# A change to a kernel

A Trainium2 kernel in Tile for eight cores. Each change is traced through the code before it is run; then its result is given, and at the end why.

## The inputs

From the reference program:

~~~python
D_MODEL = 2048
BATCH = 1
SEQ = 512
DEPTH = 1
GRID_W = 64
CTX_LEN = 256
N_MIXERS = 4
NORM_EPS = 1e-6
D_FF = 4 * D_MODEL
N_ADA = 6
FNO_GROUPS = 4
GMLP_CHUNK = 128
GMLP_HEADS = 16
GMLP_WIDTH = D_MODEL
DIFF_HEADS = 8
DIFF_HEAD_DIM = D_MODEL // DIFF_HEADS // 2
DIFF_BLOCK_Q = 128
ROPE_THETA = 10000.0
GLA_HEADS = 4
GLA_DK = D_MODEL // 2
GLA_DV = D_MODEL
GLA_DK_HEAD = GLA_DK // GLA_HEADS
GLA_DV_HEAD = GLA_DV // GLA_HEADS
GLA_GATE_RANK = 16
GLA_TAU = 16.0
GLA_CHUNK = 64
GLA_IN = 2 * GLA_DK + 2 * GLA_DV + 2 * GLA_GATE_RANK
kernel_name = 'hybrid_interleaved_fourier_gmlp_diffattn_gla_dit'
_drawn_inputs = setup_float32
def setup_float32(seed: int = 0) -> dict:
    key = jax.random.key(0)
    keys = iter(jax.random.split(key, 32))
    f32 = jnp.float32
    d = D_MODEL
    def nrm(shape, scale):
        return jax.random.normal(next(keys), shape, f32) * scale
    def gain(shape):
        return 1.0 + 0.05 * jax.random.normal(next(keys), shape, f32)
    n_a, n_b, n_c, n_d = (_layer_count(m) for m in range(N_MIXERS))
    return {
        'x': nrm((BATCH, SEQ, d), 1.0),
        'c': nrm((BATCH, d), 1.0),
        'ctx': nrm((BATCH, CTX_LEN, d), 1.0),
        'c_ctx': nrm((d,), 1.0),
        'w_ada': nrm((DEPTH, d, N_ADA * d), 0.5 * d ** -0.5),
        'b_ada': nrm((DEPTH, N_ADA * d), 0.02),
        'g_norm_mix': gain((DEPTH, d)),
        'g_norm_ffn': gain((DEPTH, d)),
        'w_ffn_in': nrm((DEPTH, d, D_FF), d ** -0.5),
        'w_ffn_out': nrm((DEPTH, D_FF, d), D_FF ** -0.5),
        'g_final': gain((d,)),
        'fno_w_out': nrm((n_a, d, d), d ** -0.5),
        'gmlp_w_in': nrm((n_b, d, 2 * GMLP_WIDTH), d ** -0.5),
        'gmlp_ln_g': gain((n_b, GMLP_WIDTH)),
        'gmlp_ln_b': nrm((n_b, GMLP_WIDTH), 0.02),
        'gmlp_w_s': nrm((n_b, GMLP_HEADS, GMLP_CHUNK, GMLP_CHUNK), GMLP_CHUNK ** -0.5),
        'gmlp_b_s': gain((n_b, GMLP_HEADS, GMLP_CHUNK)),
        'gmlp_w_out': nrm((n_b, GMLP_WIDTH, d), GMLP_WIDTH ** -0.5),
        'diff_w_in': nrm((n_c, d, 3 * d), d ** -0.5),
        'diff_lambda': nrm((n_c, 4, DIFF_HEAD_DIM), 0.1),
        'diff_subln_g': gain((n_c, 2 * DIFF_HEAD_DIM)),
        'diff_w_out': nrm((n_c, d, d), d ** -0.5),
        'gla_w_in': nrm((n_d, d, GLA_IN), d ** -0.5),
        'gla_w_gate_up': nrm((n_d, 2, GLA_GATE_RANK, GLA_DK), GLA_GATE_RANK ** -0.5),
        'gla_b_gate': nrm((n_d, 2, GLA_DK), 0.1),
        'gla_norm_g': gain((n_d, GLA_DV_HEAD)),
        'gla_w_out': nrm((n_d, GLA_DV, d), GLA_DV ** -0.5),
    }
def setup_float32(seed=0):
    import zlib
    import numpy as np
    out = dict(_drawn_inputs(seed))
    spreads = {}
    factors = {'g_norm_mix': 4.867, 'g_norm_ffn': 3.326}
    for name, (base, spread) in spreads.items():
        noise = np.random.default_rng([zlib.crc32(name.encode()), seed]).standard_normal(out[name].shape)
        drawn = base * np.exp(spread * noise) if base else spread * noise
        out[name] = jnp.asarray(drawn.astype(out[name].dtype))
    for name, factor in factors.items():
        out[name] = (out[name] * factor).astype(out[name].dtype)
    return out
def setup_inputs():
    return {k: jnp.asarray(v).astype(jnp.bfloat16) for k, v in setup_float32(0).items()}
~~~

## The kernel

This version passes the check below.

~~~python
import numpy as np
import ml_dtypes
import concourse.tile as tile
import concourse.bass as bass
from concourse import mybir
A8 = ("core_a", "core_b", "hbm")
BF = mybir.dt.bfloat16
F32 = mybir.dt.float32
ALU = mybir.AluOpType
ACTF = mybir.ActivationFunctionType
PSUM = bass.MemoryType.PSUM
N = 512
FW = 513
D = 2048
def input_shard_spec():
    return {
        "w_ffn_in": (None, None, A8),
        "w_ffn_out": (None, A8, None),
        "fno_w_out": (None, None, A8),
        "g_norm_mix": (None, A8),
        "g_norm_ffn": (None, A8),
        "g_final": (A8,),
    }
def _tables():
    s = 1.0 / np.sqrt(N)
    n = np.arange(N)[:, None].astype(np.float64)
    kc = np.arange(0, 257)[None, :]
    ks = np.arange(1, 257)[None, :]
    fn = np.concatenate([np.cos(2 * np.pi * ((n * kc) % N) / N), np.sin(2 * np.pi * ((n * ks) % N) / N)], axis=1) * s
    fn[:, 512] = 0.0
    fn = fn.reshape(4, 128, FW)[0:2].transpose(1, 0, 2).reshape(128, 2 * FW)
    wcol = np.ones((128, 1), np.float32)
    wcol[127] = 0.5
    return fn.astype(ml_dtypes.bfloat16), wcol
def kernel(tc, ins, outs):
    nc = tc.nc
    V, S, T, GP, SP = nc.vector, nc.scalar, nc.tensor, nc.gpsimd, nc.sync
    groups = [list(range(8))]
    fn_np, st_np = _tables()
    fn_d = nc.inline_tensor(fn_np, name="fn_tab")
    st_d = nc.inline_tensor(st_np, name="st_tab")
    pid = SP.partition_id()
    g512 = (pid // 2) * 512
    own = 256 * pid
    pidT = T.partition_id()
    hT = pidT % 2
    hV = V.partition_id() % 2
    hS = S.partition_id() % 2
    blkA = (pidT // 2) * 8 + 2 * (pidT % 2)
    blkB = (pidT // 2) * 8 + 2 * ((pidT + 1) % 2) + 4
    wada = ins["w_ada"][0].rearrange("(p j) (s c) -> p j s c", p=128, s=6)
    bada = ins["b_ada"][:, :].rearrange("o (s c) -> o s c", s=6)
    x2d = ins["x"][0]
    from contextlib import ExitStack
    with ExitStack() as st_:
        sb = st_.enter_context(tc.tile_pool(name="sb", bufs=1))
        ps = st_.enter_context(tc.tile_pool(name="ps", bufs=1, space=PSUM))
        hst = ExitStack()
        hd = hst.enter_context(tc.tile_pool(name="hd", bufs=1))
        def bank(i, shape, dt=F32, nm="acc"):
            return ps.tile(shape, dt, name=f"{nm}", tag=f"b{i}")
        wa1 = hd.tile([128, 16, 2, 256], BF, name="wa1")
        wga1 = hd.tile([128, 16, 256], BF, name="wga1")
        wsc2 = hd.tile([128, 16, 256], BF, name="wsc2")
        wf = hd.tile([128, 4, 4, 256], BF, name="wf")
        fn = hd.tile([128, 4, FW], BF, name="fn")
        stt = hd.tile([128, 1], F32, name="stt")
        xg = sb.tile([128, 4, N], BF, name="xg")
        gmix = hd.tile([1, 256], BF, name="gmix")
        gffn = hd.tile([1, 256], BF, name="gffn")
        c_sb = sb.tile([128, 16], BF, name="c_sb")
        em = sb.tile([128, 416], BF, name="em")
        brow = sb.tile([1, 6, 256], BF, name="brow")
        gfin = sb.tile([1, 256], BF, name="gfin")
        wsh2 = sb.tile([128, 16, 256], BF, name="wsh2", tag="w2")
        wi = sb.tile([128, 16, 1024], BF, name="wi")
        ident = em[:, 127:255]
        shiftm = em[:, 128:256]
        corner = em[:, 0:128]
        flip = em[:, 256:384]
        rsg = sb.tile([128, 8, 4], F32, name="rsg")
        adaC = sb.tile([128, 8, 4], BF, name="adaC")
        ag1A = sb.tile([128, 8, 257], BF, name="ag1A")
        ag1B = sb.tile([128, 8, 256], BF, name="ag1B")
        ag1e = sb.tile([8, 257], BF, name="ag1e")
        ssg = sb.tile([8, N], BF, name="ssg")
        h2g = [sb.tile([128, 8, N + 2], BF, name=f"h2g{j}") for j in range(2)]
        shg = sb.tile([128, 8, 2], BF, name="shg")
        rr = [sb.tile([128, 8, w], BF, name=f"rr{t}") for t, w in enumerate((256, 256, 256, 256))]
        yg = [sb.tile([128, 8, w], F32, name=f"yg{t}") for t, w in enumerate((129, 129, 129, 129))]
        shared = [rsg, adaC, ag1A, ag1B, ag1e, ssg, h2g[0], h2g[1], shg] + rr + yg
        with tc.collective(replica_groups=groups, shared_outs=[t[:] for t in shared], sems=22) as cc, \
                tc.manual_schedule():
            semi = iter(cc.sems)
            def after(d, i):
                tc.add_manual_dep(d.ins, i.ins.name, mybir.DependencyInfo(mybir.DependencyClass.Sync, mybir.DependencyReason.DATA), reason="order of loads")
            def bcast(out, in_, **kw):
                sem = next(semi)
                inc = cc.remote_dma_broadcast_einops(out, in_, remote_sem=sem, **kw)
                cc.wait_inc(sem, inc, acquire=[out])
            bulk = []
            def load(out, in_, gate=None, window=1 << 20):
                d = SP.dma_start(out=out, in_=in_)
                total = 0
                for prev, size in reversed(bulk):
                    total += size
                    if total >= window:
                        after(d, prev)
                        break
                if gate is not None:
                    after(d, gate)
                bulk.append((d, 2 * int(np.prod(out.shape))))
            wfv = ins["fno_w_out"][0].rearrange("(g t p) c -> p g t c", g=4, t=4)
            S.dma_start(out=c_sb[:], in_=ins["c"][0].rearrange("(p j) -> p j", p=128))
            S.dma_start(out=stt[:], in_=st_d[:, :])
            GP.dma_start(out=gmix[:], in_=ins["g_norm_mix"][:, :])
            GP.dma_start(out=gffn[:], in_=ins["g_norm_ffn"][:, :])
            GP.dma_start(out=gfin[:], in_=ins["g_final"][:].rearrange("(o c) -> o c", o=1))
            GP.dma_start(out=brow[:], in_=bada[:, :, bass.ds(256 * GP.partition_id(), 256)])
            load(fn[:, 0:2], fn_d[:, :].rearrange("p (t k) -> p t k", t=2))
            load(wf[:, 0], wfv[:, 0])
            load(wf[:, 1], wfv[:, 1])
            load(xg[:], x2d.rearrange("(t p) c -> p t c", p=128)[:, :, bass.ds(g512, N)])
            for g in range(2, 4):
                load(wf[:, g], wfv[:, g])
            for q in range(4):
                for s_i in range(2):
                    load(wa1[:, 4 * q:4 * q + 4, s_i], wada[:, 4 * q:4 * q + 4, s_i, bass.ds(own, 256)])
            def load_a2(w_t, s_i, q, n, **kw):
                load(w_t[:, 4 * q:4 * q + 4 * n], wada[:, 4 * q:4 * q + 4 * n, s_i, bass.ds(own, 256)], **kw)
            load_a2(wsc2, 4, 0, 2)
            load_a2(wsc2, 4, 2, 2)
            dmy = sb.tile([128, N], BF, name="dmy")
            V.memset(dmy[:], 0.0)
            epsc = sb.tile([128, 1], F32, name="epsc")
            GP.memset(epsc[:], 1e-6)
            sgn = hd.tile([128, FW], BF, name="sgn")
            V.memset(sgn[:], 1.0)
            V.memset(sgn[:, 1:FW:2], -1.0)
            for t in range(2):
                V.tensor_tensor(fn[:, 2 + t], fn[:, t], sgn[:], ALU.mult)
            ones128 = hd.tile([128, 128], BF, name="ones128")
            GP.memset(ones128[:], 1.0)
            GP.memset(em[:], 0.0)
            GP.affine_select(out=ident, in_=ones128[:], pattern=[[-1, 128]], compare_op=ALU.is_equal, fill=0.0, base=0, channel_multiplier=1)
            GP.affine_select(out=flip, in_=ones128[:], pattern=[[1, 128]], compare_op=ALU.is_equal, fill=0.0, base=-127, channel_multiplier=1)
            for g in range(4):
                GP.memset(em[:, 384 + 10 * g:385 + 10 * g], float(1 / np.sqrt(N)))
            one = sb.tile([1, 1], BF, name="one")
            GP.memset(one[:], 1.0)
            onesr = sb.tile([1, 128], BF, name="onesr")
            GP.memset(onesr[:], 1.0)
            onesc = sb.tile([128, 1], BF, name="onesc")
            GP.memset(onesc[:], 1.0)
            ones8 = sb.tile([8, 128], BF, name="ones8")
            GP.memset(ones8[:], 1.0)
            qs = [hd.tile([128, 257], F32, name=f"qs{j}") for j in range(2)]
            payB = hd.tile([128, 256], BF, name="payB")
            for j in range(2):
                GP.memset(qs[j][:, 256:257], 0.0)
            GP.memset(payB[:, 0:1], 0.0)
            def spin(i, n):
                pd = bank(i, [128, N], nm="pd")
                for _ in range(n):
                    T.matmul(pd[:], lhsT=dmy[:, 0:128], rhs=dmy[:], start=True, stop=True)
            spin(7, 10)
            sc = sb.tile([128, 16], BF, name="sc")
            S.activation(sc[:], c_sb[:], ACTF.Silu)
            warm = sb.tile([1, 1], F32, name="warm")
            S.activation(warm[:], epsc[0:1], ACTF.Sqrt)
            junk = hd.tile([128, 256], BF, name="junk")
            ssp = hd.tile([128, 4], F32, name="ssp")
            xoV = xg[:, :, bass.ds(256 * hV, 256)]
            junk2 = hd.tile([128, 256], BF, name="junk2")
            xoS = xg[:, :, bass.ds(256 * hS, 256)]
            for t in range(2):
                V.scalar_tensor_tensor(junk[:], xoV[:, t], 1.0, xoV[:, t], ALU.mult, ALU.mult, accum_out=ssp[:, t:t + 1])
                S.activation(junk2[:], xoS[:, 2 + t], ACTF.Square, accum_out=ssp[:, 2 + t:3 + t])
            bcast(rsg[:], ssp[:], repeat="R p f -> S p R f")
            wsum = hd.tile([128, 4, 2, 256], BF, name="wsum")
            def fold_rows(g):
                V.tensor_tensor(wsum[:, g:g + 2], wf[:, g:g + 2, 0:2], wf[:, g:g + 2, 2:4], ALU.add)
                V.tensor_tensor(wsum[:, g:g + 2, 0], wsum[:, g:g + 2, 0], wsum[:, g:g + 2, 1], ALU.add)
            gh = hd.tile([128, 2, 4, 2, 256], BF, name="gh")
            gi = [0]
            todo = []
            def fold_mm(pg, gp, hh, s_i, ts):
                base = 257 * s_i + (1 - s_i) + 128 * hh
                for t in ts:
                    T.matmul(pg[:], lhsT=fn[:, t, base:base + 128], rhs=wf[:, 2 * gp:2 * gp + 2, t], start=t == 0, stop=t == 3)
            def fold(gp, hh, parts=(0, 1), ts=range(4)):
                for s_i in parts:
                    pg = bank((0, 1, 2, 7)[gi[0] % 4], [128, 2, 256], nm="pg")
                    fold_mm(pg, gp, hh, s_i, ts)
                    todo.append((pg, gp, hh, s_i))
                    gi[0] += 1
                return pg
            def unload(n):
                for _ in range(n):
                    pg, gp, hh, s_i = todo.pop(0)
                    o = gh[:, hh, 2 * gp:2 * gp + 2, s_i]
                    if s_i == 0:
                        S.activation(o, pg[:], ACTF.Copy, scale=stt[:] if hh else 1.0)
                    else:
                        V.tensor_copy(o, pg[:])
            def ada_cols(out, w_t, s_i):
                for jt in range(2):
                    for jj in range(16):
                        T.matmul(out[:, jt:jt + 1], lhsT=w_t[:, jj, 128 * jt:128 * jt + 128], rhs=sc[:, jj:jj + 1], start=jj == 0, stop=False)
                    T.matmul(out[:, jt:jt + 1], lhsT=brow[:, s_i, 128 * jt:128 * jt + 128], rhs=one[:], start=False, stop=True)
            def row_cols(out, row):
                for jt in range(2):
                    T.matmul(out[:, jt:jt + 1], lhsT=row[:, 128 * jt:128 * jt + 128], rhs=one[:], start=True, stop=True)
            fold(0, 0)
            unload(2)
            fold(0, 1)
            rs = hd.tile([128, 4], F32, name="rs")
            V.tensor_reduce(rs[:], rsg[:].rearrange("p r f -> p f r"), mybir.AxisListType.X, ALU.add)
            S.activation(rs[:], rs[:], ACTF.Sqrt, scale=1.0 / D, bias=epsc[:])
            V.reciprocal(rs[:], rs[:])
            xAr = hd.tile([128, 4, 129], BF, name="xAr")
            xBr = hd.tile([128, 4, 128], BF, name="xBr")
            xAv = xg[:, :, bass.ds(128 * hV, 129)]
            xBv = xg[:, :, bass.ds(128 * ((hS + 1) % 2) + 256, 128)]
            for t in range(4):
                V.tensor_scalar(xAr[:, t], xAv[:, t], rs[:, t:t + 1], None, ALU.mult)
                S.activation(xBr[:, t], xBv[:, t, ::-1], ACTF.Copy, scale=rs[:, t:t + 1])
            unload(2)
            fold_rows(0)
            fold(1, 0)
            unload(1)
            pu = bank(4, [128, N], nm="pu")
            pv = bank(5, [128, N], nm="pv")
            pe = bank(6, [1, 257], nm="pe")
            for t in range(4):
                T.matmul(pu[:], lhsT=xAr[:, t, 1:129], rhs=fn[:, t, 0:N], start=t == 0, stop=t == 3)
            for t in range(4):
                T.matmul(pv[:], lhsT=xBr[:, t], rhs=fn[:, t, 0:N], start=t == 0, stop=t == 3)
            xoT = xg[:, :, bass.ds(256 * hT, 256)]
            pxt = bank(0, [128, 2, N], BF, nm="pxt")
            for jt in range(2):
                for t in range(4):
                    T.transpose(pxt[:, jt, 128 * t:128 * t + 128], xoT[:, t, 128 * jt:128 * jt + 128], ident)
            xT = hd.tile([128, 2, N], BF, name="xT")
            S.activation(xT[:], pxt[:], ACTF.Copy)
            unload(1)
            pada = bank(3, [128, 16], nm="pada")
            def ada1(q):
                for i in range(4):
                    s_i, jt = i // 2, i % 2
                    col = pada[:, 4 * q + i:4 * q + i + 1]
                    if q == 0:
                        T.matmul(col, lhsT=brow[:, s_i, 128 * jt:128 * jt + 128], rhs=one[:], start=True, stop=False)
                    for jj in range(4 * q, 4 * q + 4):
                        T.matmul(col, lhsT=wa1[:, jj, s_i, 128 * jt:128 * jt + 128], rhs=sc[:, jj:jj + 1], start=jj == 4 * q and q > 0, stop=jj == 4 * q + 3)
            spin(1, 1)
            pgm = bank(7, [128, 2], nm="pgm")
            row_cols(pgm, gmix)
            gmc = hd.tile([128, 2], F32, name="gmc")
            V.tensor_copy(gmc[:], pgm[:])
            for q in range(4):
                ada1(q)
            ads = hd.tile([128, 4], F32, name="ads")
            V.tensor_reduce(ads[:], pada[:, 0:16].rearrange("p (q i) -> p i q", q=4), mybir.AxisListType.X, ALU.add)
            colp = hd.tile([128, 2, 2], BF, name="colp")
            V.tensor_copy(colp[:, :, 0], ads[:, 0:2])
            cp = V.scalar_tensor_tensor(colp[:, :, 1], ads[:, 2:4], 1.0, gmc[:], ALU.add, ALU.mult)
            bcast(adaC[:], colp[:].rearrange("p j s -> p (j s)"), repeat="R p f -> S p R f")
            for t in range(4):
                T.matmul(pe[:], lhsT=xAr[:, t, 0:1], rhs=fn[:, t, 0:257], start=t == 0, stop=t == 3)
            fold(1, 1, (1,))
            spin(1, 1)
            fold_rows(2)
            load_a2(wga1, 2, 0, 2, gate=cp)
            load_a2(wga1, 2, 2, 1)
            aC = adaC[:].rearrange("p r f -> p (r f)")
            pcol = bank(3, [128, 6], nm="pcol")
            T.matmul(pcol[:, 0:2], lhsT=shiftm, rhs=aC[:, bass.ds(blkA, 2)], start=True, stop=False)
            T.matmul(pcol[:, 0:2], lhsT=corner, rhs=aC[:, bass.ds(blkA + 2, 2)], start=False, stop=True)
            T.matmul(pcol[:, 2:4], lhsT=flip, rhs=aC[:, bass.ds(blkB, 2)], start=True, stop=True)
            T.matmul(pcol[0:1, 4:6], lhsT=ident[:, 0:1], rhs=aC[:, bass.ds(blkA, 2)], start=True, stop=True)
            mc = hd.tile([128, 4], F32, name="mc")
            m0 = hd.tile([1, 2], F32, name="m0")
            V.tensor_copy(mc[:], pcol[:, 0:4])
            V.tensor_copy(m0[:], pcol[0:1, 4:6])
            mcn = hd.tile([128, 2], F32, name="mcn")
            V.tensor_scalar(mcn[:, 0:1], mc[:, 3:4], -1.0, None, ALU.mult)
            t1 = hd.tile([128, N], F32, name="t1")
            S.activation(t1[:, 257:N], pu[:, 257:N], ACTF.Copy, scale=mc[:, 1:2])
            S.activation(t1[:, 0:257], pu[:, 0:257], ACTF.Copy, scale=mc[:, 1:2])
            payA = hd.tile([128, 257], BF, name="payA")
            paye = hd.tile([1, 257], BF, name="paye")
            pb_ = V.scalar_tensor_tensor(payB[:, 1:256], pv[:, 257:N], mcn[:, 0:1], t1[:, 257:N], ALU.mult, ALU.add)
            bcast(ag1B[:], payB[:], repeat="R p f -> S p R f")
            V.tensor_tensor(mcn[:, 1:2], mc[:, 0:1], mc[:, 2:3], ALU.add)
            V.scalar_tensor_tensor(t1[:, 0:1], mcn[:, 1:2], float(np.sqrt(N)), t1[:, 0:1], ALU.mult, ALU.add)
            pl = V.scalar_tensor_tensor(payA[:], pv[:, 0:257], mc[:, 3:4], t1[:, 0:257], ALU.mult, ALU.add)
            load_a2(wga1, 2, 3, 1, gate=pl)
            bcast(ag1A[:], payA[:], repeat="R p f -> S p R f")
            V.tensor_scalar(m0[:, 0:1], m0[:, 0:1], float(np.sqrt(N)), None, ALU.mult)
            S.activation(paye[:], pe[:], ACTF.Copy, scale=m0[:, 1:2])
            S.activation(paye[:, 0:1], pe[:, 0:1], ACTF.Identity, scale=m0[:, 1:2], bias=m0[:, 0:1])
            bcast(ag1e[:], paye[:], repeat="R p f -> S (R p) f")
            fold(1, 1, (0,))
            unload(2)
            pg0 = bank(3, [8, 256], nm="pg0")
            for g in range(4):
                T.matmul(pg0[:], lhsT=em[:, 384 + 8 * g:392 + 8 * g], rhs=wsum[:, g, 0], start=g == 0, stop=g == 3)
            g0 = hd.tile([8, 256], BF, name="g0")
            V.tensor_copy(g0[:], pg0[:])
            pa = bank(1, [128, 4], nm="pa")
            row_cols(pa[:, 2:4], gffn)
            ada_cols(pa[:, 0:2], wsc2, 4)
            gfc = hd.tile([128, 2], F32, name="gfc")
            V.tensor_copy(gfc[:], pa[:, 2:4])
            m2 = sb.tile([128, 2], F32, name="m2")
            V.scalar_tensor_tensor(m2[:], pa[:, 0:2], 1.0, gfc[:], ALU.add, ALU.mult)
            xTm = hd.tile([128, 2, N], F32, name="xTm")
            for jt in range(2):
                S.activation(xTm[:, jt], xT[:, jt], ACTF.Copy, scale=m2[:, jt:jt + 1])
            pq = [bank(4 + j, [128, 256], nm="pq") for j in range(2)]
            pp = [bank(j, [128, 257], nm="pp") for j in range(2)]
            def q_mm(jt, lo, hi):
                for r in range(lo, hi):
                    T.matmul(pq[jt][:], lhsT=gh[:, r % 2, r // 2, 1, 128 * jt:128 * jt + 128], rhs=ag1B[:, r], start=r == 0, stop=r == 7)
            def p_mm(jt):
                for r in range(8):
                    T.matmul(pp[jt][:], lhsT=gh[:, r % 2, r // 2, 0, 128 * jt:128 * jt + 128], rhs=ag1A[:, r], start=r == 0, stop=False)
                T.matmul(pp[jt][:], lhsT=g0[:, 128 * jt:128 * jt + 128], rhs=ag1e[:], start=False, stop=True)
            pga = [bank(b, [128, 1], nm="pga") for b in (3, 7)]
            def ada2(lo, hi):
                for jt in range(2):
                    for jj in range(lo, hi):
                        T.matmul(pga[jt][:], lhsT=wga1[:, jj, 128 * jt:128 * jt + 128], rhs=sc[:, jj:jj + 1], start=False, stop=jj == 15)
            for jt in range(2):
                T.matmul(pga[jt][:], lhsT=brow[:, 2, 128 * jt:128 * jt + 128], rhs=one[:], start=True, stop=False)
            ada2(0, 12)
            spin(6, 2)
            q_mm(0, 0, 8)
            S.activation(qs[0][:, 0:256], pq[0][:], ACTF.Copy)
            q_mm(1, 0, 3)
            p_mm(0)
            ada2(12, 16)
            ac = sb.tile([128, 2], F32, name="ac")
            gm = sb.tile([128, 2], F32, name="gm")
            dr = hd.tile([128, 2, N], F32, name="dr")
            dx = sb.tile([128, 2, N], BF, name="dx")
            x1T = hd.tile([128, 2, N], BF, name="x1T")
            sq = hd.tile([128, 2, N], BF, name="sq")
            h2m = hd.tile([128, 2, N], BF, name="h2m")
            wiv = ins["w_ffn_in"][0].rearrange("(r j p) f -> p j r f", j=2, p=128)
            def load_wi(jt, cq, gate=None):
                load(wi[:, 8 * jt:8 * jt + 8, 256 * cq:256 * cq + 256], wiv[:, jt, :, 256 * cq:256 * cq + 256], gate=gate)
            load_wi(0, 0, gate=pl)
            def mix(jt, hf):
                if hf == 0:
                    return V.tensor_tensor(dr[:, jt, 0:257], pp[jt][:], qs[jt][:], ALU.subtract)
                return V.tensor_tensor(dr[:, jt, 511:256:-1], pp[jt][:, 1:256], qs[jt][:, 1:256], ALU.add)
            def mod(jt, lo, hi):
                return V.scalar_tensor_tensor(h2m[:, jt, lo:hi], dr[:, jt, lo:hi], gm[:, jt:jt + 1], xTm[:, jt, lo:hi], ALU.mult, ALU.add)
            mix(0, 0)
            V.tensor_tensor(gm[:, 0:1], pga[0][:], m2[:, 0:1], ALU.mult)
            mod(0, 0, 256)
            bcast(h2g[0][:, :, 0:256], h2m[:, 0, 0:256], repeat="R p f -> S p R f")
            mix(0, 1)
            hm0 = mod(0, 256, N)
            load_wi(0, 1, gate=hm0)
            bcast(h2g[0][:, :, 256:N], h2m[:, 0, 256:N], repeat="R p f -> S p R f")
            q_mm(1, 3, 8)
            S.activation(qs[1][:, 0:256], pq[1][:], ACTF.Copy)
            p_mm(1)
            V.tensor_tensor(gm[:, 1:2], pga[1][:], m2[:, 1:2], ALU.mult)
            for jt in range(2):
                V.tensor_copy(ac[:, jt:jt + 1], pga[jt][:])
            mix(1, 0)
            mix(1, 1)
            hm = mod(1, 0, N)
            bcast(h2g[1][:, :, 0:N], h2m[:, 1], repeat="R p f -> S p R f")
            load_wi(1, 0, gate=hm)
            for jt in range(2):
                S.activation(dx[:, jt], dr[:, jt], ACTF.Copy, scale=ac[:, jt:jt + 1])
                V.tensor_tensor(x1T[:, jt], dx[:, jt], xT[:, jt], ALU.add)
                S.activation(sq[:, jt], x1T[:, jt], ACTF.Square)
            for q in range(2):
                load(wsh2[:, 8 * q:8 * q + 8], wada[:, 8 * q:8 * q + 8, 3, bass.ds(own, 256)])
            load_wi(1, 1)
            for jt in range(2):
                for cq in range(2, 4):
                    load_wi(jt, cq)
            scf = sb.tile([128, 16], F32, name="scf")
            acc = sb.tile([128, 256], F32, name="acc")
            shb = sb.tile([128, 256], BF, name="shb")
            ga2b = sb.tile([128, 256], BF, name="ga2b")
            V.tensor_copy(scf[:], sc[:])
            def colsum(out, w_t, lo, hi, last):
                for j in range(lo, hi):
                    o = out if j == last else acc
                    if j == 0:
                        V.tensor_scalar(o[:], w_t[:, j], scf[:, j:j + 1], None, ALU.mult)
                    else:
                        V.scalar_tensor_tensor(o[:], w_t[:, j], scf[:, j:j + 1], acc[:], ALU.mult, ALU.add)
            def wi_t(j, r):
                return wi[:, 8 * j + r]
            pss = bank(6, [1, N], nm="pss")
            ssrow = sb.tile([1, N], BF, name="ssrow")
            hst.close()
            tl = st_.enter_context(tc.tile_pool(name="tl", bufs=1, reuse_waits="tile"))
            wk = st_.enter_context(tc.tile_pool(name="wk", bufs=2, reuse_waits="tile"))
            wo = tl.tile([128, 8, D], BF, name="wo")
            wov = ins["w_ffn_out"][0].rearrange("(k p) d -> p k d", p=128)
            aT = tl.tile([128, 8, N], BF, name="aT")
            bcol = sb.tile([128, 8], F32, name="bcol")
            rs2 = tl.tile([128, N], F32, name="rs2")
            tts = {}
            rls = {}
            def scale_z(f, zs):
                tts[f] = tl.tile([128, N], F32, name=f"tt{f % 5}", tag=f"tt{f % 5}")
                w = N // len(zs)
                for i, z in enumerate(zs):
                    V.tensor_tensor(tts[f][:, w * i:w * i + w], z[:, 0:w], rs2[:, w * i:w * i + w], ALU.mult)
            def act_a(f):
                rls[f] = wk.tile([128, N], F32, name="rl")
                S.activation(rls[f][:], tts[f][:], ACTF.Relu, bias=bcol[:, f:f + 1])
            def act_b(f):
                V.tensor_tensor(aT[:, f], rls[f][:], rls[f][:], ALU.mult)
            zb = {f: [bank(2 * f + i, [128, 256], nm="z") for i in range(2)] for f in range(2)}
            zb[2] = [bank(4, [128, N], nm="z")]
            zb[3] = [bank(5, [128, N], nm="z")]
            def z_mm(f, j, i=None):
                for ii in range(len(zb[f])) if i is None else (i,):
                    w = N // len(zb[f])
                    for r in range(8):
                        T.matmul(zb[f][ii][:], lhsT=wi_t(j, r)[:, 128 * f:128 * f + 128], rhs=h2g[j][:, r, w * ii:w * ii + w], start=j == 0 and r == 0, stop=j == 1 and r == 7)
            def bias(fs, b):
                pb = bank(b, [128, 8], nm="pb")
                for ff in fs:
                    for jj in range(2):
                        for r in range(8):
                            T.matmul(pb[:, ff:ff + 1], lhsT=wi_t(jj, r)[:, 128 * ff:128 * ff + 128], rhs=shg[:, r, jj:jj + 1],
                                     start=jj == 0 and r == 0, stop=jj == 1 and r == 7)
                V.tensor_copy(bcol[:, fs[0]:fs[-1] + 1], pb[:, fs[0]:fs[-1] + 1])
            for i in range(2):
                for f in range(2):
                    z_mm(f, 0, i)
            z_mm(2, 0)
            for jt in range(2):
                T.matmul(pss[:], lhsT=onesc[:], rhs=sq[:, jt], start=jt == 0, stop=jt == 1)
            V.tensor_copy(ssrow[:], pss[:])
            bcast(ssg[:], ssrow[:], repeat="R p f -> S (R p) f")
            colsum(shb, wsh2, 0, 6, 5)
            z_mm(3, 0)
            z_mm(0, 1)
            prs = bank(6, [128, N], nm="prs")
            T.matmul(prs[:], lhsT=ones8[:], rhs=ssg[:], start=True, stop=True)
            S.activation(rs2[:], prs[:], ACTF.Sqrt, scale=1.0 / D, bias=epsc[:])
            V.reciprocal(rs2[:], rs2[:])
            z_mm(1, 1)
            psh = bank(6, [128, 2], nm="psh")
            for jt in range(2):
                for jj in range(6, 16):
                    T.matmul(psh[:, jt:jt + 1], lhsT=wsh2[:, jj, 128 * jt:128 * jt + 128], rhs=sc[:, jj:jj + 1], start=jj == 6, stop=False)
                T.matmul(psh[:, jt:jt + 1], lhsT=brow[:, 3, 128 * jt:128 * jt + 128], rhs=one[:], start=False, stop=False)
                T.matmul(psh[:, jt:jt + 1], lhsT=shb[:, 128 * jt:128 * jt + 128], rhs=onesc[:], start=False, stop=True)
            shc = sb.tile([128, 2], BF, name="shc")
            S.activation(shc[:], psh[:], ACTF.Copy)
            bcast(shg[:], shc[:], repeat="R p f -> S p R f")
            for j in range(2):
                V.tensor_copy(h2g[j][:, :, N:N + 1], shg[:, :, j:j + 1])
            wga2 = sb.tile([128, 16, 256], BF, name="wga2", tag="w2")
            for q in range(2):
                load(wga2[:, 8 * q:8 * q + 8], wada[:, 8 * q:8 * q + 8, 5, bass.ds(own, 256)])
            for k in range(8):
                load(wo[:, k], wov[:, k])
            for f in range(2, 4):
                z_mm(f, 1)
            for f in range(4):
                scale_z(f, zb[f])
            colsum(ga2b, wga2, 0, 8, 15)
            for f in range(4, 8):
                b0, b1 = {4: (6, 7), 5: (1, 2), 6: (3, 4), 7: (5, 6)}[f]
                za, zc = bank(b0, [128, 256], nm="z"), bank(b1, [128, 257], nm="z")
                for j in range(2):
                    for r in range(8):
                        w = wi_t(j, r)[:, 128 * f:128 * f + 128]
                        fl = dict(start=j == 0 and r == 0, stop=j == 1 and r == 7)
                        T.matmul(za[:], lhsT=w, rhs=h2g[j][:, r, 0:256], **fl)
                        T.matmul(zc[:], lhsT=w, rhs=h2g[j][:, r, 256:513], **fl)
                if f == 4:
                    bias(range(0, 4), 0)
                    for ff in range(4):
                        act_a(ff)
                        if ff:
                            act_b(ff - 1)
                scale_z(f, [za, zc])
                V.tensor_copy(bcol[:, f:f + 1], zc[:, 256:257])
                act_a(f)
                act_b(f - 1)
                if f < 6:
                    colsum(ga2b, wga2, (8, 12)[f - 4], (12, 16)[f - 4], 15)
            act_b(7)
            onesq = tl.tile([128, 128], BF, name="onesq")
            V.memset(onesq[:], 1.0)
            gr = tl.tile([128, 2, 256], F32, name="gr")
            x1k = tl.tile([128, 4, 256], F32, name="x1k")
            def late_b():
                pgr = bank(6, [128, 2, 256], nm="pgr")
                T.matmul(pgr[:, 0], lhsT=onesq[:], rhs=ga2b[:], start=True, stop=False)
                T.matmul(pgr[:, 0], lhsT=onesr[:], rhs=brow[:, 5], start=False, stop=True)
                T.matmul(pgr[:, 1], lhsT=onesr[:], rhs=gfin[:], start=True, stop=True)
                S.activation(gr[:], pgr[:], ACTF.Copy)
            def late_c(ts):
                for t in ts:
                    px = bank(6 + t % 2, [128, 256], BF, nm="px")
                    for jt in range(2):
                        T.transpose(px[:, 128 * jt:128 * jt + 128], dx[:, jt, 128 * t:128 * t + 128], ident)
                    V.tensor_tensor(x1k[:, t], px[:], xoV[:, t], ALU.add)
            def ffn_out(t, mid, mid_k={}):
                if -1 in mid:
                    mid[-1]()
                sd = wk.tile([128, D], BF, name="sd")
                pos = [bank((4 * t + n) % 6, [128, N], nm="po") for n in range(4)]
                def mm(n, k):
                    T.matmul(pos[n][:], lhsT=aT[:, k, 128 * t:128 * t + 128], rhs=wo[:, k, N * n:N * n + N], start=k == 0, stop=k == 7)
                if t == 0:
                    for k in range(6):
                        for n in range(4):
                            mm(n, k)
                        if k in mid_k:
                            mid_k[k]()
                for n in range(4):
                    for k in range(6 if t == 0 else 0, 8):
                        mm(n, k)
                    if n % 2:
                        S.activation(sd[:, N * n:N * n + N], pos[n][:], ACTF.Copy)
                    else:
                        V.tensor_copy(sd[:, N * n:N * n + N], pos[n][:])
                    if n in mid:
                        mid[n]()
                bcast(rr[t][:], sd[:].rearrange("p (s f) -> p s f", s=8), rearrange="R p S f -> S p R f")
            def finish(t):
                xx = wk.tile([128, 256], F32, name="xx")
                s4 = wk.tile([128, 4, 256], F32, name="s4")
                V.tensor_tensor(s4[:], rr[t][:, 0:4], rr[t][:, 4:8], ALU.add)
                V.tensor_tensor(s4[:, 0:2], s4[:, 0:2], s4[:, 2:4], ALU.add)
                V.tensor_tensor(s4[:, 0], s4[:, 0], s4[:, 1], ALU.add)
                V.tensor_tensor(xx[:], s4[:, 0], gr[:, 0], ALU.mult)
                V.tensor_tensor(xx[:], xx[:], x1k[:, t], ALU.add)
                y = wk.tile([128, 129], F32, name="y")
                jk = wk.tile([128, 256], BF, name="jk")
                S.activation(jk[:], xx[:], ACTF.Square, accum_out=y[:, 128:129])
                V.tensor_tensor(y[:, 0:128].bitcast(BF), xx[:], gr[:, 1], ALU.mult)
                bcast(yg[t][:], y[:], repeat="R p f -> S p R f")
            def last_out():
                sd = wk.tile([128, D], BF, name="sd")
                xx = wk.tile([128, 256], F32, name="xx")
                jk = wk.tile([128, 256], BF, name="jk")
                y = wk.tile([128, 129], F32, name="y")
                sp = wk.tile([128, 3], F32, name="sp")
                parts = ((0, 128), (128, 192), (192, 256))
                sds = [sd[:, 8 * lo:8 * hi].rearrange("p (s f) -> p s f", s=8) for lo, hi in parts]
                prs = {}
                def group(n, b, lo, hi):
                    po = bank(b, [128, hi - lo, 64], nm="po")
                    for k in range(8):
                        T.matmul(po[:], lhsT=aT[:, k, 384:512], rhs=wo[:, k].rearrange("p (s n i) -> p n s i", s=8, n=4)[:, n, lo:hi], start=k == 0, stop=k == 7)
                    return po
                def send(i):
                    lo, hi = parts[i]
                    bcast(rr[3][:, :, lo:hi], sds[i], rearrange="R p S f -> S p R f")
                def reduce(i):
                    lo, hi = parts[i]
                    prs[i] = bank((6, 7, 5)[i], [128, hi - lo], nm="pr")
                    for r in range(8):
                        T.matmul(prs[i][:], lhsT=ident, rhs=rr[3][:, r, lo:hi], start=r == 0, stop=r == 7)
                def residual(i):
                    lo, hi = parts[i]
                    V.tensor_tensor(xx[:, lo:hi], prs[i][:], gr[:, 0, lo:hi], ALU.mult)
                    V.tensor_tensor(xx[:, lo:hi], xx[:, lo:hi], x1k[:, 3, lo:hi], ALU.add)
                    S.activation(jk[:, lo:hi], xx[:, lo:hi], ACTF.Square, accum_out=sp[:, i:i + 1])
                    V.tensor_tensor(y[:, lo // 2:hi // 2].bitcast(BF), xx[:, lo:hi], gr[:, 1, lo:hi], ALU.mult)
                    if i == 2:
                        return V.tensor_reduce(y[:, 128:129], sp[:], mybir.AxisListType.X, ALU.add)
                def gather(i):
                    lo, hi = parts[i][0] // 2, parts[i][1] // 2 + (i == 2)
                    bcast(yg[3][:, :, lo:hi], y[:, lo:hi], repeat="R p f -> S p R f")
                po = group(0, 0, 0, 8)
                V.tensor_copy(sds[0][:, :, 0:64], po[:])
                po = group(1, 1, 0, 8)
                S.activation(sds[0][:, :, 64:128], po[:], ACTF.Copy)
                send(0)
                finish(2)
                po = group(2, 2, 0, 8)
                S.activation(sds[1], po[:], ACTF.Copy)
                send(1)
                reduce(0)
                residual(0)
                po = group(3, 3, 0, 4)
                V.tensor_copy(sds[2][:, 0:4], po[:])
                po = group(3, 4, 4, 8)
                S.activation(sds[2][:, 4:8], po[:], ACTF.Copy)
                send(2)
                gather(0)
                o2 = store(2)
                reduce(1)
                residual(1)
                gather(1)
                reduce(2)
                after(o2, residual(2))
                gather(2)
            def store(t):
                st = wk.tile([128, 2], F32, name="st")
                V.tensor_reduce(st[:, 0:1], yg[t][:, :, 128:129], mybir.AxisListType.XY, ALU.add)
                S.activation(st[:, 1:2], st[:, 0:1], ACTF.Sqrt, scale=1.0 / D, bias=epsc[:])
                V.reciprocal(st[:, 0:1], st[:, 1:2])
                ot = wk.tile([128, 8, 256], BF, name="ot")
                if t == 3:
                    V.tensor_scalar(ot[:, 0:4], yg[t][:, 0:4, 0:128].bitcast(BF), st[:, 0:1], None, ALU.mult)
                    SP.dma_start(out=outs[0][0, 128 * t:128 * t + 128, 0:1024], in_=ot[:, 0:4].rearrange("p r f -> p (r f)"))
                    V.tensor_scalar(ot[:, 4:6], yg[t][:, 4:6, 0:128].bitcast(BF), st[:, 0:1], None, ALU.mult)
                    S.activation(ot[:, 6:8], yg[t][:, 6:8, 0:128].bitcast(BF), ACTF.Copy, scale=st[:, 0:1])
                    return S.dma_start(out=outs[0][0, 128 * t:128 * t + 128, 1024:D], in_=ot[:, 4:8].rearrange("p r f -> p (r f)"))
                V.tensor_scalar(ot[:, 0:6], yg[t][:, 0:6, 0:128].bitcast(BF), st[:, 0:1], None, ALU.mult)
                S.activation(ot[:, 6:8], yg[t][:, 6:8, 0:128].bitcast(BF), ACTF.Copy, scale=st[:, 0:1])
                return SP.dma_start(out=outs[0][0, 128 * t:128 * t + 128, :], in_=ot[:].rearrange("p r f -> p (r f)"))
            ffn_out(0, {3: lambda: late_c([2, 3])}, {3: late_b, 5: lambda: late_c([0, 1])})
            ffn_out(1, {1: lambda: finish(0)})
            ffn_out(2, {-1: lambda: store(0), 0: lambda: finish(1)})
            store(1)
            last_out()
            store(3)
~~~

## The check

Each version is built for the chip and then run in the instruction-level simulator with its race detector on. The run must end, and the outputs must be finite and agree with the reference within bounds. A version can fail by a data race, a semaphore race, a deadlock, NaN or inf, wrong values, a read of memory that it has not written, or a refusal by the build. The simulator fills memory that was never written with NaN and refuses most reads of bytes that still belong to an earlier tile. Tile gives a tile its slot at its first write; tiles of one tag take their slots in the order in which the code first writes them, while other ready work may be reordered; a deadlock over slots is found when the kernel is built. The race detector takes semaphore waits and drains, with what follows from them, as order. Queue order serves between TensorE's matmuls and transposes, except in the row-tile case below; on another engine it does not order a compute instruction's write after an earlier compute instruction's read, whatever the distance. It also counts as data races, when nothing orders them, two engines on one PSUM bank and 32-partition quadrant, reads included; two matmuls from different row tiles of one tiling mode into one bank and quadrant; and two Pool instructions in which different Q7 cores both read or both write the same 16 partitions, the cores being counted from each operand's start partition. A wait on an engine's compute instruction covers its earlier compute instructions. Most reads of SBUF or PSUM bytes last written under another tensor's name are refused, padding included.

## Change 1, to the kernel above

~~~diff
--- before.py
+++ after.py
@@ -308,6 +308,7 @@
                 T.matmul(pg0[:], lhsT=em[:, 384 + 8 * g:392 + 8 * g], rhs=wsum[:, g, 0], start=g == 0, stop=g == 3)
             g0 = hd.tile([8, 256], BF, name="g0")
             V.tensor_copy(g0[:], pg0[:])
+            spin(6, 2)
             pa = bank(1, [128, 4], nm="pa")
             row_cols(pa[:, 2:4], gffn)
             ada_cols(pa[:, 0:2], wsc2, 4)
@@ -335,10 +336,8 @@
             for jt in range(2):
                 T.matmul(pga[jt][:], lhsT=brow[:, 2, 128 * jt:128 * jt + 128], rhs=one[:], start=True, stop=False)
             ada2(0, 12)
-            spin(6, 2)
             q_mm(0, 0, 8)
             S.activation(qs[0][:, 0:256], pq[0][:], ACTF.Copy)
-            q_mm(1, 0, 3)
             p_mm(0)
             ada2(12, 16)
             ac = sb.tile([128, 2], F32, name="ac")
@@ -366,7 +365,7 @@
             hm0 = mod(0, 256, N)
             load_wi(0, 1, gate=hm0)
             bcast(h2g[0][:, :, 256:N], h2m[:, 0, 256:N], repeat="R p f -> S p R f")
-            q_mm(1, 3, 8)
+            q_mm(1, 0, 8)
             S.activation(qs[1][:, 0:256], pq[1][:], ACTF.Copy)
             p_mm(1)
             V.tensor_tensor(gm[:, 1:2], pga[1][:], m2[:, 1:2], ALU.mult)
@@ -431,14 +430,6 @@
                     w = N // len(zb[f])
                     for r in range(8):
                         T.matmul(zb[f][ii][:], lhsT=wi_t(j, r)[:, 128 * f:128 * f + 128], rhs=h2g[j][:, r, w * ii:w * ii + w], start=j == 0 and r == 0, stop=j == 1 and r == 7)
-            def bias(fs, b):
-                pb = bank(b, [128, 8], nm="pb")
-                for ff in fs:
-                    for jj in range(2):
-                        for r in range(8):
-                            T.matmul(pb[:, ff:ff + 1], lhsT=wi_t(jj, r)[:, 128 * ff:128 * ff + 128], rhs=shg[:, r, jj:jj + 1],
-                                     start=jj == 0 and r == 0, stop=jj == 1 and r == 7)
-                V.tensor_copy(bcol[:, fs[0]:fs[-1] + 1], pb[:, fs[0]:fs[-1] + 1])
             for i in range(2):
                 for f in range(2):
                     z_mm(f, 0, i)
@@ -475,7 +466,24 @@
                 z_mm(f, 1)
             for f in range(4):
                 scale_z(f, zb[f])
-            colsum(ga2b, wga2, 0, 8, 15)
+            tmp = [sb.tile([128, 256], F32, name=f"tmp{i}") for i in range(2)]
+            gacc = sb.tile([128, 256], F32, name="gacc")
+            for j in range(16):
+                d = gacc if j == 0 else tmp[j % 2]
+                GP.tensor_scalar(d[:], wga2[:, j], scf[:, j:j + 1], None, ALU.mult)
+                if j:
+                    GP.tensor_tensor((ga2b if j == 15 else gacc)[:], gacc[:], d[:], ALU.add)
+            shf = sb.tile([128, 8, 2], F32, name="shf")
+            V.tensor_copy(shf[:], shg[:])
+            bacc = tl.tile([128, N], F32, name="bacc")
+            bb = tl.tile([128, N], BF, name="bb")
+            for i in range(16):
+                j, r = i // 8, i % 8
+                o = bb if i == 15 else bacc
+                if i == 0:
+                    V.tensor_scalar(o[:], wi_t(j, r)[:, 0:N], shf[:, r, j:j + 1], None, ALU.mult)
+                else:
+                    V.scalar_tensor_tensor(o[:], wi_t(j, r)[:, 0:N], shf[:, r, j:j + 1], bacc[:], ALU.mult, ALU.add)
             for f in range(4, 8):
                 b0, b1 = {4: (6, 7), 5: (1, 2), 6: (3, 4), 7: (5, 6)}[f]
                 za, zc = bank(b0, [128, 256], nm="z"), bank(b1, [128, 257], nm="z")
@@ -486,7 +494,10 @@
                         T.matmul(za[:], lhsT=w, rhs=h2g[j][:, r, 0:256], **fl)
                         T.matmul(zc[:], lhsT=w, rhs=h2g[j][:, r, 256:513], **fl)
                 if f == 4:
-                    bias(range(0, 4), 0)
+                    pb = bank(0, [128, 4], nm="pb")
+                    for ff in range(4):
+                        T.matmul(pb[:, ff:ff + 1], lhsT=bb[:, 128 * ff:128 * ff + 128], rhs=onesc[:], start=True, stop=True)
+                    V.tensor_copy(bcol[:, 0:4], pb[:])
                     for ff in range(4):
                         act_a(ff)
                         if ff:
@@ -495,8 +506,6 @@
                 V.tensor_copy(bcol[:, f:f + 1], zc[:, 256:257])
                 act_a(f)
                 act_b(f - 1)
-                if f < 6:
-                    colsum(ga2b, wga2, (8, 12)[f - 4], (12, 16)[f - 4], 15)
             act_b(7)
             onesq = tl.tile([128, 128], BF, name="onesq")
             V.memset(onesq[:], 1.0)
~~~

### Trace

1. The hunks, in the diff's order.
   - Hunk 1 adds `spin(6, 2)` before `pa`: tag `b6`, tile `pd`.
   - Hunk 2 drops the later `spin(6, 2)` and `q_mm(1, 0, 3)`.
   - Hunk 3 turns `q_mm(1, 3, 8)` into `q_mm(1, 0, 8)`: bank 5, `pq[1]`.
   - Hunk 4 removes the function `bias`.
   - Hunk 5 removes the first `ga2b` colsum. It adds `tmp0`, `tmp1`, `gacc`, `shf` in pool `sb` and `bacc`, `bb` in pool `tl`, with a GpSimd loop and a Vector loop of 16 trips each.
   - Hunk 6 replaces the bias call by four matmuls into `pb`, bank 0, shape [128, 4].
   - Hunk 7 removes the colsum pieces for f = 4 and 5.

2. Hunk 1: can the moved spin overwrite something live in bank 6? The earlier `b6` tile is `pe`, whose last readers are the two `S.activation(paye...)` lines, traced before this point. The next `b6` tile is `pss`, far later. The first-write order `pe`, `pd`, `pss` is what it was. `dmy` was written by `V.memset(dmy[:], 0.0)`. Tile's tracking makes `pd` wait for ScalarE's reads of `pe`, and those reads depend on `pe`'s matmuls, `mc` and `m0`, none of which needs this spin. No cycle.

3. Hunks 2 and 3: is `pq[1]` still one complete sum? `q_mm(1, 0, 8)` runs r = 0 with start, r = 1 to 6 plain, r = 7 with stop, all into bank 5, with no other writer there. `pv`, the earlier `b5` tile, was last read for `payA`. The copy into `qs[1]` follows directly, and `mix(1, 0)` comes after it. `p_mm(0)` needs `ag1A` and `ag1e`, both broadcast earlier in the text, so dropping three matmuls before it removes no needed wait. The group is intact.

4. Hunk 5, GpSimd loop. At j = 0, `d = gacc`, written with `wga2[:, 0] * scf[:, 0]`, and no add runs. At j = 1, `tmp[1]` is written and `gacc = gacc + tmp[1]`. At j = 8, `tmp[0]` is rewritten after its read at j = 6. At j = 15, `tmp[1]` is written and `ga2b = gacc + tmp[1]`. All 16 products enter once. Every operand is SBUF and starts at partition 0, so each Q7 core stays on its own 16 partitions, and no PSUM operand appears. The reuse of `tmp` after an earlier read on Pool goes through tile names, and Tile makes the semaphores for it. `scf` comes from `V.tensor_copy(scf[:], sc[:])`, and `wga2` from two loads traced before.

5. Who reads `ga2b`? `late_b` does, through `onesq`, after the new writer in text order. The old pieces wrote `acc` through `colsum`; `acc` stays in use for `shb` alone. Hunk 7 therefore leaves no reader without a writer.

6. Hunk 5, Vector loop. `shf` is [128, 8, 2] fp32, copied from `shg`, whose broadcast carries `acquire=[out]`. Trip i = 0 has j = 0, r = 0 and writes `bacc`. Trip 8 has j = 1, r = 0 and adds `wi[:, 8, 0:512]` times `shf[:, 0, 1]`. Trip 15 writes `bb` from `bacc`. That is the same sum over (j, r) as the removed `bias`, with the partition sum left to `onesc`. The rounding of `bb` to bf16 is of the same kind as that of `shb`.

7. Hunk 6: do four start matmuls in bank 0 harm each other? Each writes one column, is a whole group, and accumulates nothing later. The Trainium skill's PSUM page says `first_mm` clears bits and not data, so earlier columns survive. Bank 0 was `zb[0][0]`, read by `scale_z(0, zb[0])` before. The lhsT is `bb[:, 128*ff:128*ff+128]` and the rhs is `onesc`, both bf16. `bcol[:, 0:4]` is written before `act_a(0)`.

8. Space: does the tail phase still fit? The first phase is `sb` plus `hd`. `hd` is about 86 KB, giving about 205,000 bytes, so it is the smaller. The tail phase is `sb` + `tl` + `wk`, summed in bytes per partition with 32-byte padding.
   - `sb` before: xg 4096, c_sb 32, em 832, brow 3072, gfin 512, w2 8192, wi 32768, rsg 128, adaC 64, ag1A 4128, ag1B 4096, ag1e 544, ssg 1024, h2g 16448, shg 32, rr 16384, yg 16512, dmy 1024, epsc 32, one 32, onesr 256, onesc 32, ones8 256, sc 32, warm 32, m2/ac/gm 96, dx 2048, scf 64, acc 1024, shb 512, ga2b 512, ssrow 1024, bcol 32, shc 32. Sum 115,904.
   - `tl` before: wo 32768, aT 8192, rs2 2048, tt0 to tt4 10240, onesq 256, gr 2048, x1k 4096. Sum 59,648.
   - `wk`, two buffers: rl 2048, sd 4096, xx 1024, s4 4096, y 544, jk 512, sp 32, st 32, ot 4096 make 16,480, doubled 32,960.
   - Total before: 208,512.

9. The growth: `tmp0` and `tmp1` 2048, `gacc` 1024, `shf` 64, `bacc` 2048, `bb` 1024. That is 6,208, giving 214,720. The Trainium skill's SBUF page gives 224 KiB active less 16 KiB of descriptor scratch, about 208 KiB, which is 212,992. The old total fits by 4,480; the new one exceeds it by 1,728.

10. Could something share slots and close this? `wsh2` and `wga2` already share `w2`, and the `tt` tiles already share five tags; both are counted once. None of the six new names shares a tag with an old one: `tmp{i}` gives two tags, and the others are new. `sb`, `tl` and `wk` are all open together after `hst.close()`. `hd` is already excluded. No printed line recovers 1,728 bytes. The remaining doubt is the exact size that the builder allows, which the skill gives as approximate.

11. Weighing. The arithmetic, the PSUM groups and the ordering all close on printed lines. The space sum does not: the three live pools need 214,720 bytes against about 212,992. That would be met first, when the kernel is built. The forecast is a refusal for lack of space, with some doubt over the exact limit.

Verdict before the run: the build refuses it (chance of passing: 24 in 100).

### Result

The version was refused by the build.

~~~text
ValueError: Not enough space for pool "wk" with 32.1875 kb per partition, max_allocated=0 in MemoryType.SB. There was 30.34375 kb per partition left
Pool allocated at kernel.py:459
~~~

## Trying a fix

Step 9 found it: 32.1875 kb is step 8's 32,960 bytes for `wk`, and 30.34375 kb left is 31,072, so 1,888 bytes lack, not 1,728. Sharing `tt4`'s equal-sized slot with `bacc` frees 2,048; `tt4` is first written after `bb` has consumed `bacc`.

~~~diff
--- before.py
+++ after.py
@@ -476,5 +476,5 @@
             shf = sb.tile([128, 8, 2], F32, name="shf")
             V.tensor_copy(shf[:], shg[:])
-            bacc = tl.tile([128, N], F32, name="bacc")
+            bacc = tl.tile([128, N], F32, name="bacc", tag="tt4")
             bb = tl.tile([128, N], BF, name="bb")
             for i in range(16):
~~~

The saving of 2,048 bytes leaves 160 beyond what `wk` needs. Only `scale_z(4, ...)` takes tag `tt4` afterwards; it rewrites all 512 columns on VectorE after the last read of `bacc`, and nothing that `bacc` needs depends on it, so no slot cycle appears. The GpSimd sum, the bf16 `bb` and the `pb` matmuls each trace cleanly. The narrow space margin rests on the message's own figures. Chance of passing: 89 in 100.

The patched version was refused by the build.

~~~text
(Activation: I-259)Source Kernel "test_kernel:timed_kernel"File "kernel.py",line 227 [INTERNAL_ERROR] [NCC_IBIR243] Access pattern out of bounds. Pattern: [[2048,128],[-1,128]] - Please open a support ticket at https:/issues/new. You may also be able to obtain more information using the 'XLA_IR_DEBUG' and 'XLA_HLO_DEBUG' environment variables.
~~~

### A second try, on top of the first

The space refusal is gone; a fault that it hid now shows. The message names an Activation at line 227 with pattern [[2048,128],[-1,128]]. A row of `xg` is 4 * 512 = 2048 elements, and only `xBv[:, t, ::-1]` reads 128 of them backwards, from an offset computed with `hS`. The indices used, 256 to 511 of each block, lie inside `xg`. Forward reads at computed offsets, such as `xoS`, are not named. The unpatched kernel builds with this line, so the trigger is likely where the new tiles put `xg` while the backward pattern is bounded without its computed offset. A repair can keep the reversed `xBr` without a backward read at a computed offset. Reversing the write does so: `xBr` has a fixed offset, like the backward write of `dr`.

~~~diff
--- before.py
+++ after.py
@@ -225,5 +225,5 @@
             for t in range(4):
                 V.tensor_scalar(xAr[:, t], xAv[:, t], rs[:, t:t + 1], None, ALU.mult)
-                S.activation(xBr[:, t], xBv[:, t, ::-1], ACTF.Copy, scale=rs[:, t:t + 1])
+                S.activation(xBr[:, t, ::-1], xBv[:, t], ACTF.Copy, scale=rs[:, t:t + 1])
             unload(2)
             fold_rows(0)
~~~

Element i of the source now lands at 127 - i, the same values as before, and all 128 columns are written. The write runs from column 127 to 0 of each block, inside `xBr`, and the read goes forward like that of `xoS`. No tile, size or dependence changes, so the 160 spare bytes stay. The risk is that the builder objects to placement rather than direction, or that the GpSimd sum holds a further fault. Chance of passing: 77 in 100.

The patched version passed the check.

The pass confirms that the shared slot frees enough and that the build takes the reversed write; the patched version was not run on a chip. It cures both refusals and keeps the whole change; `tt4` must now wait for `bacc`, which VectorE's program order already put first. That the new tiles' placement of `xg` triggered the second message is unproven, and so is "a fault that it hid": the slot sharing may have brought it out.

## Why change 1 failed

Pools that are open together must fit in one SBUF partition, each tag counted once per buffer. What protected the kernel before was spare room of 4,320 bytes; the change's six new tags take 6,208.

The second refusal concerns a pattern's bounds. `xBv[:, t, ::-1]` steps backwards from an offset held in a register. Its elements lie inside `xg`, and the unchanged kernel builds with the same line, so the line alone does not bring the refusal about, and the access itself is not wrong. What tipped the bound is not shown; the place of `xg` is a likely reading. What the runs bear out is that a forward read at the computed offset, with the reversal moved to the fixed-offset write of `xBr`, is accepted and gives the same values. For this refusal the patch only satisfies the build's bounds test; it mends no fault that a chip would meet. The space is really freed: `bacc` is dead once `bb` is written, before `scale_z(4, ...)` fills all 512 columns of `tt4`.

On a chip. The build refuses this version, so no program exists and nothing reaches a chip.

The trace in hindsight. Steps 8 and 9 decided it. Step 9 is wrong in amount: "the new one exceeds it by 1,728"; the message gives 1,888. Its 181,760 for `sb` and `tl` plus the 31,072 left make 212,832, so 212,992 is 160 too many, or 160 bytes went uncounted; which is not printed. Likewise its "The old total fits by 4,480" is 4,320, and step 10 repeats the 1,728. The doubt over the limit was too small to matter. Step 2 says the reads of `pe` depend on "`mc` and `m0`"; both `paye` lines name only `m0`. No step looked at the backward read of `xg`, on which the build stopped once the space fitted. With the patched version passing, the GpSimd sum, the VectorE sum and the `pb` matmuls, as steps 4, 6 and 7 traced them, hold in the check.

To carry over. When a change adds tiles with tags of their own, or enlarges the largest tile of a tag, add up all pools open at the same time in padded bytes, times `bufs`, and compare with about 208 KiB, allowing a few hundred bytes of doubt. After a space refusal, expect that later build checks have not run yet.
